# A change to a kernel

A Trainium2 kernel in raw Bass. Each change is traced through the code before it is run; then its result is given, and at the end why.

## The inputs

From the reference program:

~~~python
D_MODEL = 1024
BATCH = 1
SEQ = 512
DEPTH = 2
DEC_BATCH = 8
DEC_SEQ = 4
PAST_LEN = 2048
PAGE_SIZE = 128
N_EVEN = (DEPTH + 1) // 2
N_ODD = DEPTH // 2
EPS = 1e-6
D_FF = ((8 * D_MODEL // 3 + 255) // 256) * 256
POOL_WIDTH = D_MODEL // 4
POOL_WINDOWS = (2, 4, 8, 16)
POOL_GROUPS = len(POOL_WINDOWS)
POOL_GDIM = POOL_WIDTH // POOL_GROUPS
POOL_BUF = max(POOL_WINDOWS) - 1
ML_HEADS = 4
ML_WIDTH = D_MODEL - POOL_WIDTH
ML_DH = ML_WIDTH // ML_HEADS
ML_CHUNK = 64
FORGET_BIAS = 3.0
EVEN_IN = POOL_WIDTH + 4 * ML_WIDTH + 2 * ML_HEADS
NSA_HEADS = 12
HEAD_DIM = 64
NSA_WIDTH = NSA_HEADS * HEAD_DIM
KV_HEADS = 2
GQ = NSA_HEADS // KV_HEADS
KV_W = KV_HEADS * HEAD_DIM
CMP_STRIDE = 16
CMP_BLOCK = 2 * CMP_STRIDE
CMP_LEAD = CMP_BLOCK // CMP_STRIDE - 1
SEL_BLOCK = 64
RATIO = SEL_BLOCK // CMP_STRIDE
SEL_TOPN = 16
WINDOW = 512
Q_BLOCK = 64
CONV_CH = D_MODEL - NSA_WIDTH
CONV_K = 3
ODD_IN = NSA_WIDTH + 6 * KV_W + 3 * NSA_HEADS + 3 * CONV_CH
~~~

The reference program's inputs, by name, type and shape:

~~~text
x_prompt: float32 [1, 512, 1024]
x_sample: float32 [8, 4, 1024]
state_pool: float32 [1, 8, 15, 256]
state_mlstm_c: float32 [1, 8, 4, 192, 192]
state_mlstm_n: float32 [1, 8, 4, 192]
state_mlstm_m: float32 [1, 8, 4]
cache_nsa_kv: float32 [1, 160, 128, 4, 2, 64]
state_win_kv: float32 [1, 8, 512, 2, 2, 64]
state_conv: float32 [1, 8, 2, 256]
page_table: int32 [8, 16]
norm_g: float32 [2, 3, 1024]
final_g: float32 [1024]
w_ffn_in: float32 [2, 2, 1024, 5632]
w_ffn_out: float32 [2, 2, 2816, 1024]
w_in_even: float32 [1, 1024, 3336]
b_gate_even: float32 [1, 8]
w_pool: float32 [1, 4, 64, 64]
pool_scale: float32 [1, 256]
w_out_even: float32 [1, 1024, 1024]
w_in_odd: float32 [1, 1024, 2340]
cmp_pos_w: float32 [1, 2, 32]
cmp_w: float32 [1, 2, 64, 64]
cmp_b: float32 [1, 2, 64]
conv_w: float32 [1, 3, 256]
w_out_odd: float32 [1, 1024, 1024]
~~~

## The kernel

This version passes the check below. Parts that the changes do not touch are left out, as marked.

~~~python
from contextlib import ExitStack
import numpy as np
import concourse.bass as bass
from concourse import mybir
F32 = mybir.dt.float32
F32R = mybir.dt.float32r
I32 = mybir.dt.int32
ALU = mybir.AluOpType
ACT = mybir.ActivationFunctionType
AX = mybir.AxisListType
ds = bass.ds
D = 1024
NK = D // 128
SEQ = 512
# ... lines 15 to 17 left out
T = SEQ + TS
HALF = T // 2
SPLIT = SEQ - HALF
# ... lines 21 to 23 left out
DFF = 2816
NF = DFF // 128
# ... lines 26 to 29 left out
KTILES = 5
# ... lines 31 to 38 left out
STEPS_FFN = NF // 2 + 8
# ... lines 40 to 51 left out
def make_consts():
    parts, at = [], {}
    def put(name, a):
# ... lines 55 to 57 left out
        at[name] = (sum(x.shape[1] for x in parts), full.shape[1])
# ... lines 59 to 63 left out
    put("eps", np.full((128, 1), EPS))
    put("mean", np.full((128, 128), 1.0 / D))
# ... lines 66 to 106 left out
NCONST = CONSTS.shape[1]
# ... lines 108 to 120 left out
class Chain:
    def __init__(self, eng, sem):
        self.eng, self.sem, self.n, self.moving = eng, sem, 0, 0
    def after(self, ins):
        ins.then_inc(self.sem, 1)
        self.n += 1
        self.eng.wait_ge(self.sem, self.n + self.moving)
# ... lines 128 to 135 left out
def trunk(nc, x_prompt, x_sample, state_pool, state_mlstm_c, state_mlstm_n, state_mlstm_m,
          cache_nsa_kv, state_win_kv, state_conv, page_table,
          norm_g, final_g, w_ffn_in, w_ffn_out, w_in_even, b_gate_even, w_pool, pool_scale,
          w_out_even, w_in_odd, cmp_pos_w, cmp_w, cmp_b, conv_w, w_out_odd, consts,
# ... lines 140 to 142 left out
    with ctx:
# ... lines 144 to 146 left out
        def sem(name):
            return ctx.enter_context(nc.semaphore(name))
# ... lines 149 to 161 left out
        h_hi, h_lo = over("h_hi", "h", 0, [128, NK, T]), over("h_lo", "pages_t", 0, [128, NK, T])
        GC = 12
        g_hi = over("g_hi", "arena_t", 0, [128, GC, T])
        g_lo = over("g_lo", "arena_t", GC * T, [128, GC, T])
        w_split = over("w_split", "pages_t", NK * T, [128, 2, 2, 2048])
        h_raw = pages_t[:, NK * T + 8192:NK * T + 8192 + 4 * T].rearrange("p (i t) -> p i t", i=4)
        cst = sb("cst", [128, NCONST])
        vecs = sb("vecs", [128, 64])
        ns = sb("ns", [128, 5 * T])
        pt = sb("pt", [1, NB * NPG], I32)
        ps = ctx.enter_context(nc.psum_tensor("ps", [128, 8, 512], F32))
        def const(name, rows=128):
            a, n = CAT[name]
            return cst[0:rows, a:a + n]
        ident, ones = const("ident"), const("ones")
        gain = lambda r, c: vecs[:, 8 * r + c:8 * r + c + 1]
        V_POOL, V_CONV = 56, 58
# ... lines 179 to 196 stand in the diff
        down_free = sem("down_free")
        hraw_ready, hhi_ready = sem("hraw_ready"), sem("hhi_ready")
        y_flipped, y_copied, y_stored = sem("y_flipped"), sem("y_copied"), sem("y_stored")
        stored = sem("stored")
# ... lines 201 to 207 stand in the diff
        def use_step(pe, n, moved=0):
            pe.wait_ge(weights_in[n % 2], 32 * (n // 2 + 1) + moved)
        def slot(n, *shape):
            v = ring[:, n % 2, 0:int(np.prod(shape))]
            if len(shape) == 2:
                return v.rearrange("p (k n) -> p k n", k=shape[0])
            return v.rearrange("p (a k n) -> p a k n", a=shape[0], k=shape[1])
        def load(sp, n, out_in, moved=0, split=None):
            if split is None:
                sp.wait_ge(step_done, n - 1 + moved)
            elif n >= 2:
                sp.wait_ge(split_lo, split + moved)
# ... lines 220 to 222 left out
        PART = 38
        UP_AT, DOWN_AT = (0, 20), (12, 30)
        def part_views(n, m):
            u = m % 2
            if m < 12 or 20 <= m < 30:
                raw = slot(n, 2, NK, 256)[:, :, :, 128 * u:128 * u + 128]
                hl = [w_split[:, u, i, :].rearrange("p (a k n) -> p a k n", a=2, k=NK) for i in range(2)]
            else:
                k = PASSES[m >= 30][1]
# ... lines 232 to 237 stand in the diff
            after_mixer = f in (1, 3)
            def up(j, at, i4=0, j2=False):
                n = base + j
                v = slot(n, 2, NK, 256)
                load(sp, n, [(v[:, 0], w_in[:, :, ds(at, 256)]),
                             (v[:, 1], w_in[:, :, ds(at + DFF, 256)])],
                     i4, None if j2 else PART * f + 2 * j - 2)
            def down(j, p, at, i4):
                n = base + j
                k0, k = PASSES[p]
                v = slot(n, k, 256)
                load(sp, n, [(v[:, 0:6], w_out[:, k0:k0 + 6, ds(at, 256)]),
                             (v[:, 6:k], w_out[:, k0 + 6:k0 + k, ds(at, 256)])], i4, PART * f + 2 * j - 2)
            for j in range(2):
                up(j, 256 * j, 0, after_mixer)
            with sp.Fori(0, 2) as i:
                for u in range(2):
                    up(2 + u, i * 512 + 512 + 256 * u, i * 4)
            with sp.Fori(0, 2) as i:
                for u in range(2):
                    down(6 + u, 0, i * 512 + 256 * u, i * 4)
            with sp.Fori(0, 2) as i:
                for u in range(2):
                    up(10 + u, i * 512 + 1536 + 256 * u, i * 4)
            up(14, 2560)
            with sp.Fori(0, 2) as i:
                for u in range(2):
                    down(15 + u, 1, i * 512 + 256 * u, i * 4)
        def pe_ffn(pe, f, base):
            r = FFN_NORM[f]
            def product(b, w_hi, w_lo, x_hi, x_lo, first, last):
                for q, (w, v) in enumerate(((w_hi, x_hi), (w_hi, x_lo), (w_lo, x_hi))):
                    for s in range(2):
                        mm = pe.matmul(ps[:, b + s, 0:HALF], w, v[:, HALF * s:HALF * s + HALF],
                                       start=first and q == 0, stop=last and q == 2)
                return mm
            def up(m, i):
                u, c = m % 2, m if m < 12 else m - 8
# ... lines 276 to 286 stand in the diff
                k0, n = PASSES[p]
                _, hi, lo = part_views(base, m)
                pe.wait_ge(split_lo, PART * f + m + 1 + moved)
                c = m - DOWN_AT[p]
                pe.wait_ge(down_free, DOWN_BASE[r] + 10 * p + c + 1 + moved)
# ... lines 292 to 311 stand in the diff
                if p == 0:
                    with pe.Fori(0, 2) as i:
                        for j in range(4):
                            down(DOWN_AT[0] + j, 0, i * 4)
# ... lines 316 to 328 stand in the diff
            n = base + m // 2
            raw, hi, _ = part_views(n, m)
            act.wait_ge(weights_in[n % 2], 32 * (n // 2 + 1) + moved * 32)
            if PART * f + m >= 2:
                act.wait_ge(part_done, PART * f + m - 1 + moved * 4)
            act.copy(hi, raw).then_inc(split_hi, 1)
        def dve_split(dve, f, base, m, i=None):
            moved = 0 if i is None else i
            raw, hi, lo = part_views(base + m // 2, m)
            dve.wait_ge(split_hi, PART * f + m + 1 + moved * 4)
            dve.tensor_tensor(lo, raw, hi.bitcast(F32), ALU.subtract).then_inc(split_lo, 1)
        def dve_first_part(dve, f, base):
            raw, hi, _ = part_views(base, 0)
            dve.wait_ge(weights_in[base % 2], 32 * (base // 2 + 1))
            dve.tensor_copy(hi, raw).then_inc(split_hi, 1)
            dve_split(dve, f, base, 0)
# ... lines 345 to 353 stand in the diff
                    for j in range(4):
                        up(UP_AT[p] + j, i, None)
                for j in range(8, n):
                    up(UP_AT[p] + j, 0, None)
                for j in range(NK):
                    if p == 0 or j < 6:
# ... lines 360 to 377 stand in the diff
            for p, (k0, n) in enumerate(PASSES):
                with dve.Fori(0, 2) as i:
                    for j in range(4):
                        up(UP_AT[p] + j, p, i)
                for j in range(8, n):
                    up(UP_AT[p] + j, p, 0)
                    if j == n - 2:
                        dve.wait_ge(up_free, 24 * f + 2 + k0 + n - 1)
                        dve.sem_inc(down_free, 2)
# ... lines 387 to 396 stand in the diff
                    dve.wait_ge(step_done, base + per * (u + 1) + i * (2 * per))
                    for c in range(2):
                        xs = x[:, ds(i * 4 + 2 * u + c, 1)].rearrange("p a (s t) -> p (a s) t", s=2)
                        add = dve.scalar_tensor_tensor(out=xs, in0=banks(4 * u + 2 * c), scalar=scale,
                                                       in1=xs, op0=ALU.mult, op1=ALU.add)
# ... lines 402 to 487 stand in the diff
            k, m = in_.shape[0], int(np.prod(in_.shape[1:]))
            if k == 128 and m == 128:
# ... lines 490 to 498 stand in the diff
                    pe.wait_ge(x_copied, t - 1)
                    pe.wait_ge(x_taken, t - 1)
                for c in range(NK):
                    mm = flip(pe, ps[:, 2 * (t % 2) + c // 4, 128 * (c % 4):128 * (c % 4) + tok_tile(t)],
# ... lines 503 to 509 stand in the diff
            sp.dma_start(gain_rows[58:64, :], conv_w[0].rearrange("j (c p) -> (j c) p", p=128)).then_inc(inputs_in, 16)
            for t in range(4):
                sp.dma_start(xt[:, t, :], x_prompt[0, 128 * t:128 * t + 128, :]).then_inc(x_in[t], 16)
            sp.dma_start(xt[0:TS, 4, :], x_sample.rearrange("b t n -> (b t) n")).then_inc(x_in[4], 16)
# ... lines 514 to 526 stand in the diff
        def pe_final(pe):
            pe.wait_ge(h_ready, NK * 7)
            for t in range(KTILES):
                w = tok_tile(t)
                if t >= 2:
                    pe.wait_ge(y_copied, t - 1)
                for c in range(NK):
                    mm = flip(pe, ps[0:w, 4 + 2 * (t % 2) + c // 4, 128 * (c % 4):128 * (c % 4) + 128],
                              h[:, c, 128 * t:128 * t + w])
                mm.then_inc(y_flipped, 1)
        def act_final(act):
            for t in range(KTILES):
# ... lines 539 to 541 left out
                act.copy(yt[0:w, t, :].rearrange("p (b n) -> p b n", b=2), ps[0:w, b:b + 2, :]).then_inc(y_copied, 1)
# ... lines 543 to 545 left out
            act.wait_ge(y_stored, 16 * KTILES)
        A, G = Arena(arena_t, A_SIZE), Arena(pages_t, G_SIZE)
        qT, kT, ogT = A.take(6, T), A.take(6, T), A.take(6, T)
        vtok = A.take(KTILES, 768)
        acol, wkcol, dec_b = A.take(KTILES, H4), A.take(KTILES, H4), A.take(H4)
# ... lines 551 to 589 left out
        hot = lambda hd, n: const("onehot4", 4)[:, hd:hd + 1].broadcast_to([4, n])
# ... lines 591 to 596 left out
        esplit_hi, esplit_lo, epart_done, epart_out = (sem(n) for n in (
            "esplit_hi", "esplit_lo", "epart_done", "epart_out"))
# ... lines 599 to 621 left out
        def load_even(sp):
# ... lines 623 to 625 left out
            load(sp, n, [(v[:, :, 0:256], w[:, :, 0:256]), (v[:, :, 256:264], w[:, :, 3328:3336])], 0, PART - 2)
            for i in range(6):
                n = STEP_EVEN + 1 + i
                v = slot(n, NK, 512)
                if i == 0:
                    sp.wait_ge(split_lo, PART)
# ... lines 632 to 643 left out
            with sp.Fori(0, 2) as i:
# ... lines 645 to 659 left out
        def dve_even_first(dve):
            raw, hi, lo = even_part(0)
# ... lines 662 to 664 left out
            dve.tensor_copy(eight(hi[:, :, 0:32]), raws)
            dve.tensor_copy(hi[:, :, 32:36], raw[:, :, 4:8]).then_inc(esplit_hi, 1)
            dve.wait_ge(esplit_hi, 1)
            dve.tensor_tensor(eight(lo[:, :, 0:32]), raws, eight(hi[:, :, 0:32]).bitcast(F32), ALU.subtract)
            dve.tensor_tensor(lo[:, :, 32:36], raw[:, :, 4:8], hi[:, :, 32:36].bitcast(F32), ALU.subtract
                              ).then_inc(esplit_lo, 1)
        def act_even_split(act, m):
            n = STEP_EVEN + m // 2
            raw, hi, _ = even_part(m)
            act.wait_ge(weights_in[n % 2], 32 * (n // 2 + 1))
            if m >= 2:
                act.wait_ge(epart_done, m - 1)
            act.copy(hi, raw).then_inc(esplit_hi, 1)
        def dve_even_split(dve, m):
            raw, hi, lo = even_part(m)
            dve.wait_ge(esplit_hi, m + 1)
            dve.tensor_tensor(lo, raw, hi.bitcast(F32), ALU.subtract).then_inc(esplit_lo, 1)
        def pool_even(po, C):
            po.wait_ge(down_free, DOWN_BASE[1])
# ... lines 684 to 694 left out
            po.wait_ge(h_ready, NK * 2)
# ... lines 696 to 699 left out
            for e, a, b in ((uep, w2p, w4p), (ues, w2s, w4s)):
                v = lambda t, lo, hi: t[..., lo:hi]
# ... lines 702 to 716 left out
            for c in range(2):
                po.tensor_tensor(ms[:, c], ms[:, c], ues[:, c, :, 15:15 + NT], ALU.subtract).then_inc(mixed_ready, 1)
# ... lines 719 to 777 left out
        def pe_out(pe, q, base, u, i, rhs):
            n = base + u
            use_step(pe, n, i * 32)
            pe.wait_ge(down_free, DOWN_BASE[q] + u + 1 + i * 2)
# ... lines 782 to 788 left out
        def pe_even(pe):
            def chunk(m, c, rows_m):
                u = m % 2
                _, hi, lo = even_part(m)
                for k in range(NK):
                    if m == 0:
                        pe.wait_ge(h_ready, NK + k + 1)
# ... lines 796 to 822 left out
            def flip_gates():
# ... lines 824 to 833 left out
                flip(pe, ps[0:NB, 0, 64:68], drow[0:4, 96:104]).then_inc(cols_flip, 1)
# ... lines 835 to 858 left out
            pe.sem_inc(step_done, 7)
# ... lines 860 to 873 left out
        def pe_even_heads(pe):
# ... lines 875 to 905 left out
            def weigh(out, lhs, w):
                for j in range(4):
                    at = 128 * j
                    mm = pe.matmul(out[:, at:at + 128], lhs(j), w[:, at:at + 128], start=(j == 0), stop=True,
                                   skip_group_check=True)
                    if j < 3:
                        o, n = OFF[j]
                        pe.matmul(out[:, at + 128:SEQ], lhs(j), w[:, o:o + n], start=(j == 0), stop=False,
                                  skip_group_check=True)
# ... lines 915 to 1052 left out
        def act_even(act):
# ... lines 1054 to 1056 left out
            act.activation(g_l[0:4], g_e[0:4], ACT.Ln, bias=1.0).then_inc(gl_ready, 1)
            act_even_split(act, 2)
            act.wait_ge(epart_done, 2)
            for c in range(2):
                for s, lo, hi, at in ((0, 0, HALF, 0), (1, 0, SPLIT, HALF)):
                    act.copy(uep[:, c, 15 + at:15 + at + hi - lo], ps[:, 4 + 2 * c + s, lo:hi]).then_inc(u_ready, 1)
                last = ps[:, 5 + 2 * c, SPLIT:HALF]
                act.copy(u_last[:, c, :], last)
                act.copy(ues[:, c, :, 15:15 + NT], last.rearrange("p (b t) -> p b t", b=NB)).then_inc(u_ready, 1)
            act.sem_inc(epart_out, 1)
# ... lines 1067 to 1071 left out
            act.copy(u_rows[0:15, 0], ps[0:15, 5, 0:256]).then_inc(rows_ready, 1)
            act.copy(u_rows[0:TS, 1], ps[0:TS, 6, 0:256]).then_inc(rows_ready, 1)
# ... lines 1074 to 1130 left out
            for hd in range(H4):
# ... lines 1132 to 1137 left out
                act.copy(c_new_p[hd % 2][0:EC + 1], ps[0:EC + 1, 7, 0:2 * DH]).then_inc(cp_ready, 1)
            act.wait_ge(kflip_done, 7)
            act.copy(ktokd[:, 0:512], ps[:, 0, :]).then_inc(ktok_ready, 1)
            act.copy(ktokd[:, 512:768], ps[:, 1, 0:256]).then_inc(ktok_ready, 1)
# ... lines 1142 to 1158 left out
            for n in range(NB * H4):
# ... lines 1160 to 1162 left out
                act.copy(cT[n % 8][0:EC], ps[0:EC, n % 2, 0:2 * DH].rearrange("p (d e) -> p d e", d=2)).then_inc(cT_ready, 1)
                if n == 23:
                    act.wait_ge(cq_done, 4)
                    act.copy(y_tok[0], ps[:, 7, 0:2 * DH]).then_inc(dact_ready, 1)
            act.wait_ge(cq_done, 8)
            act.copy(y_tok[1], ps[:, 2, 0:2 * DH]).then_inc(dact_ready, 1)
        def dve_even(dve, C):
            dve.wait_ge(epart_done, 1)
            dve.wait_ge(ein, 64)
            dve.tensor_scalar(halves(g_i[0:4]), banks(0, 4), b_i[0:4], None, ALU.add).then_inc(gf_ready, 1)
            C.after(dve.tensor_copy(halves(g_f[0:4]), ps[32:36, 0:2, 0:HALF]))
            dve.tensor_scalar(g_f[0:4], g_f[0:4], b_f[0:4], None, ALU.add).then_inc(gf_ready, 1)
# ... lines 1175 to 1202 left out
            dve.tensor_tensor(drow[0:4, 96:104], m0[0:4], Ms[:, :, 3], ALU.subtract).then_inc(gate_rows, 1)
            dve.tensor_scalar(g_wk[0:4, 0:SEQ], g_a[0:4, 0:SEQ], M[:, SEQ - 1:SEQ], None, ALU.subtract).then_inc(gate_rows, 1)
            dve.tensor_tensor(g_wk[0:4, SEQ:T].rearrange("p (b t) -> p b t", b=NB), as_,
                              Ms[:, :, 3].unsqueeze(2).broadcast_to([4, NB, NT]), ALU.subtract).then_inc(gate_rows, 1)
# ... lines 1207 to 1217 left out
            dve.tensor_tensor(wkb[0:TS], wkcol[0:TS, 4].unsqueeze(2).broadcast_to([TS, H4, NB]),
                              const("of_batch", TS).unsqueeze(1).broadcast_to([TS, H4, NB]), ALU.mult).then_inc(cols_ready, 1)
# ... lines 1220 to 1237 left out
            def weighted(hd):
                w = wt[hd % 2]
                dve.wait_ge(w_ready, 4 * hd + 4)
                for b, lo, n in ((0, 0, 512), (1, 512, 512), (2, 1024, 256)):
                    dve.wait_ge(s_done, 3 * hd + b + 1)
                    dve.tensor_tensor(w[:, lo:lo + n], w[:, lo:lo + n], ps[:, b, 0:n], ALU.mult).then_inc(sT_ready, 1)
# ... lines 1244 to 1286 left out
            for n in range(NB * H4):
# ... lines 1288 to 1291 left out
                dve.scalar_tensor_tensor(out=c, in0=c, scalar=dec_s[0:EC, hd, b:b + 1], in1=ps[0:EC, 3 + b % 4, 0:2 * DH],
                                         op0=ALU.mult, op1=ALU.add).then_inc(cn_ready, 1)
            dve.wait_ge(dd_done, 3)
            for hd in range(H4):
                dve.scalar_tensor_tensor(out=nS[0:NB, hd], in0=nS[0:NB, hd], scalar=dec_b[0:NB, hd:hd + 1],
                                         in1=ps[0:NB, hd // 2, DH * (hd % 2):DH * (hd % 2) + DH],
                                         op0=ALU.mult, op1=ALU.add).then_inc(ddve_ready, 1)
# ... lines 1299 to 1302 left out
            dve.sem_inc(down_free, 2)
# ... lines 1304 to 1325 left out
        bias = ns[:, 0:4 * SEQ].rearrange("p (u g k) -> p u g k", u=2, g=2)
# ... lines 1327 to 1407 left out
        def pool_odd(po, C):
            po.wait_ge(h_ready, NK * 5)
# ... lines 1410 to 1414 left out
            for kv in range(2):
                for c in range(9):
                    lo, hi = max(0, 16 * (c - 1)), min(128, 16 * (c - 1) + 32)
                    j = lo - 16 * (c - 1)
                    po.dma_start(cmp_a[lo:hi, kv, c:c + 1],
                                 cmp_pos_w[0, kv, j:j + hi - lo].rearrange("(j o) -> j o", o=1)).then_inc(cm_in, 16)
# ... lines 1421 to 1479 left out
        def pool_queries(po):
# ... lines 1481 to 1488 left out
            def cmp_shift(p):
                po.wait_ge(cs_stats, 2 * p + 1)
                po.tensor_tensor(blocks(p), blocks(p), wide(mc[:, p % 2]), ALU.subtract).then_inc(cs_pool, 1)
# ... lines 1492 to 1545 left out
        def compress(pe, b, at, src, rows_pages, kv, cols):
            pe.matmul(ps[:, b, at:at + cols], ident, zeros[:, 0:cols], start=True, stop=False, skip_group_check=True)
            for p in range(rows_pages):
                lo = 1 if p == 0 else 0
                hi = 8 if p == rows_pages - 1 else 9
# ... lines 1551 to 1554 left out
        def pe_odd(pe):
            pe.wait_ge(h_ready, NK * 5)
# ... lines 1557 to 1585 left out
            for p in range(GQ):
# ... lines 1587 to 1599 left out
                if p % 3 == 2:
                    pe.sem_inc(step_done, 1)
# ... lines 1602 to 1727 left out
        def pe_pair(pe, i, last=False):
# ... lines 1729 to 1771 left out
            pe.matmul(ps[:, 4, 128:128 + NCS], const("same_query"), pcS[:, 0:NCS], start=True, stop=True).then_inc(imp_done, 1)
# ... lines 1773 to 1782 left out
            flip(pe, ps[0:NCS, 5, 0:128], pcS[:, 0:NCS]).then_inc(tp_done, 1)
# ... lines 1784 to 1803 left out
        def act_odd(act):
            for u in range(2):
                act.wait_ge(step_done, STEP_ODD + u + 1)
                for t in range(KTILES):
                    r = tok_tile(t)
                    act.copy(kvtok[0:r, t, 384 * u:384 * u + 384], ps[0:r, (5 * u + t) % 8, 0:384]).then_inc(kv_ready, 1)
# ... lines 1810 to 1812 left out
            for c in range(2):
                act.copy(halves(bgT[:, c]), banks(2 * c)).then_inc(bg_ready, 1)
            act.wait_ge(cg_done, 1)
            for c in range(2):
                act.copy(halves(cgT[:, c]), banks(4 + 2 * c)).then_inc(cg_ready, 1)
            s = HD ** -0.5
            for p in range(GQ):
                b = 4 + 2 * (p % 2)
                act.wait_ge(q_done, p + 1)
                act.mul(qTp[:, p, 0:HALF], ps[:, b, 0:HALF], -s).then_inc(q_ready, 1)
                act.mul(qTp[:, p, HALF:SEQ], ps[:, b + 1, 0:SPLIT], -s).then_inc(q_ready, 1)
                if p == 0:
                    act.wait_ge(zeroed, 8)
                for g in range(2):
                    r = slice(64 * g, 64 * g + 64)
                    act.mul(qB[r, :, 32 * g + 4 * p:32 * g + 4 * p + NT],
                            ps[r, b + 1, SPLIT:HALF].rearrange("p (b t) -> p b t", b=NB), s).then_inc(q_ready, 1)
            act.wait_ge(ktf_done, 1)
            for kt, b in ((ktS, 4), (ktW, 6)):
                act.copy(kt[:, 0:SEQ], ps[:, b, :]).then_inc(kt_ready, 1)
                act.copy(kt[:, SEQ:T], ps[:, b + 1, 0:TS]).then_inc(kt_ready, 1)
            act.wait_ge(prefix_flip, 2)
            act.copy(cvs[:, :, :, 0:2], ps[:, 0, 0:4 * NB].rearrange("p (c b j) -> p c b j", c=2, b=NB)).then_inc(prefix_ready, 1)
# ... lines 1836 to 1840 left out
            act.copy(c_rows[0:2, 0], ps[0:2, 4, 0:256]).then_inc(rows_ready, 1)
            act.copy(c_rows[0:2 * NB, 1], ps[0:2 * NB, 5, 0:256]).then_inc(rows_ready, 1)
            act.wait_ge(kc_done, 1)
            act.wait_ge(cm_in, 16 * 27)
            act.activation(kcT_p, ps[:, 2, 0:32], ACT.Identity, bias=k_bias).then_inc(kc_ready, 1)
# ... lines 1846 to 1850 left out
        def act_queries(act):
# ... lines 1852 to 1858 left out
            for s in range(NU + 5):
# ... lines 1860 to 1862 left out
                if s >= 4 and s - 4 < NU:
# ... lines 1864 to 1867 left out
                    act.copy(probT[s % 2][:, 0, 0:n], ps[:, 4, 0:n]).then_inc(pt_act, 1)
# ... lines 1869 to 1872 left out
                if k == 3 and p < GQ:
                    act.wait_ge(cs_flip, p + 1)
                    act.copy(ptC[:, p % 2], ps[:, 6 + p % 2, 256:512]).then_inc(ptc_ready, 1)
                if k == 4 and p >= 1:
                    act.wait_ge(pv_done, 8 * p)
                    act.copy(oT[:, p - 1, 0:SEQ], ps[:, 6 + (p - 1) % 2, :]).then_inc(o_ready, 1)
        def act_pre(act, i):
            act.wait_ge(sums_done, i + 1)
            act.copy(pre_k.rearrange("p a b n -> p (a b n)"), ps[:, 0, :]).then_inc(sums_ready, 1)
            act.wait_ge(pre_done, i + 2)
            act.copy(preS.rearrange("p a n -> p (a n)"), ps[:, 1, :]).then_inc(pre_ready, 1)
        def act_pair(act, i, last=False):
            act.wait_ge(kc_done, i + 2)
            act.activation(kcS.rearrange("p b n -> p (b n)"), ps[:, 2, 0:256], ACT.Identity, bias=k_bias).then_inc(kc_ready, 1)
            for c in range(5):
# ... lines 1888 to 1891 left out
                act.copy(ktc[c % 2], ps[:, b:b + 2, :]).then_inc(ktc_ready, 1)
# ... lines 1893 to 1896 left out
            for k, (s, m) in enumerate(((sW, 2), (sS, 1))):
                act.wait_ge(negs_ready, i * 2 + k + 1)
                act.activation(s, s, ACT.Exp, bias=mx[:, m:m + 1], accum_out=rs[:, m:m + 1]).then_inc(exps_ready, 1)
# ... lines 1900 to 1902 left out
            for b in range(3):
                act.copy(pT[:, 4 * b:4 * b + 4].rearrange("p t q -> p (t q)"), ps[:, b, :]).then_inc(pTa_ready, 1)
        def dve_odd(dve, C):
            dve.wait_ge(step_done, STEP_ODD + 4)
            dve.wait_ge(cg_ready, 2)
            for c in range(2):
# ... lines 1909 to 1911 left out
                C.after(dve.tensor_tensor(cvs[:, c, :, 2:2 + NT], cgT[:, c, SEQ:T].rearrange("p (b t) -> p b t", b=NB),
                                          ps[:, 2 * c + 1, SPLIT:HALF].rearrange("p (b t) -> p b t", b=NB), ALU.mult))
# ... lines 1914 to 1916 left out
            dve.tensor_tensor(vc_p, ps[:, 3, 0:128], v_bias, ALU.add).then_inc(vc_ready, 1)
# ... lines 1918 to 1921 left out
            dve.sem_inc(pair_free, 1)
            per = 28
            with dve.Fori(0, NB // 2) as i:
                C.loop(i, per, lambda: dve_pair(dve, C, i))
            C.skip(per * (NB // 2 - 1))
            dve.sem_inc(down_free, 2)
            dve_add(dve, 4, STEP_OOUT, 1, 1.0)
        def dve_queries(dve, C):
            ns_ = const("neg_slope")
            slope = lambda p, g: ns_[:, GQ * g + p:GQ * g + p + 1]
            gates = lambda t: t.rearrange("p t (g i a) -> p t g i a", g=2, i=GQ)
            def biases(p):
                for g in range(2):
                    C.after(dve.tensor_scalar(bias[:, p % 2, g], const("dist"), slope(p, g), -1.0, ALU.mult, ALU.mult))
            def scores(s):
# ... lines 1937 to 1941 left out
                for g in range(2):
                    dve.tensor_tensor_reduce(out=prob[s % 6][:, g, 0:n], in0=bias[:, p % 2, g, SEQ - n:SEQ],
                                             in1=ps[:, 2 * (s % 2) + g, 0:n], scale=1.0, scalar=3e38,
                                             op0=ALU.add, op1=ALU.min, accum_out=mn[:, s % 6, g:g + 1]
# ... lines 1946 to 1954 left out
            def cmp_max(p):
                dve.wait_ge(cs_done, 2 * p + 2)
                for g in range(2):
                    at = slice(128 * g, 128 * g + 128)
                    C.after(dve.scalar_tensor_tensor(out=sc_p[:, p % 2, at], in0=const("dist_cmp"), scalar=slope(p, g),
                                                     in1=ps[:, 6 + p % 2, at], op0=ALU.mult, op1=ALU.subtract))
                C.after(dve.tensor_reduce(mc[:, p % 2], sc_p[:, p % 2].rearrange("p (j n) -> p j n", n=32), AX.X, ALU.max))
                dve.tensor_scalar(mc[:, p % 2], mc[:, p % 2], -1e20, None, ALU.max).then_inc(cs_stats, 1)
            def cmp_coef(p):
                c = cc[:, p % 2]
                dve.wait_ge(cs_exp, p + 1)
                C.after(dve.tensor_reduce(c, sc_p[:, p % 2].rearrange("p (j n) -> p j n", n=32), AX.X, ALU.add))
# ... lines 1967 to 1990 left out
        def dve_pair(dve, C, i):
            nsr = const("neg_slope_row")
            dve.tensor_scalar(qP, qB[:, ds(i * 2, 2)], 1.0, None, ALU.mult).then_inc(qP_ready, 1)
            dve.tensor_scalar(eP[0:TS], const("row_token", TS)[:, ds(i * 128, 128)], 1.0, None, ALU.mult).then_inc(qP_ready, 1)
            dve.wait_ge(kc_done, i + 2)
            dve.tensor_tensor(vcS[0:NCS], ps[0:NCS, 3, 0:256].rearrange("p (b n) -> p b n", b=2),
                              v_bias[0:NCS].unsqueeze(1).broadcast_to([NCS, 2, 128]), ALU.add).then_inc(vc_ready, 1)
            pc = pcS[:, 0:NCS]
            dve.wait_ge(scs_done, i + 1)
            C.after(dve.scalar_tensor_tensor(out=pc, in0=const("dist_cmp_s")[:, 0:NCS], scalar=nsr, in1=ps[:, 4, 0:NCS],
                                             op0=ALU.mult, op1=ALU.add))
            C.after(dve.tensor_reduce(mx[:, 0:1], pc, AX.X, ALU.max))
            dve.tensor_scalar(mx[:, 0:1], mx[:, 0:1], -1e20, -1.0, ALU.max, ALU.mult).then_inc(negc_ready, 1)
            def evacuate(c):
                dve.wait_ge(sk_done, i * 5 + c + 1)
                b = ps[:, 2 + c % 2, :]
                if c < 4:
                    e = dve.scalar_tensor_tensor(
                        out=sS[:, 512 * c:512 * c + 512].rearrange("p (b k) -> p b k", b=8),
                        in0=const("dist_blk").unsqueeze(1).broadcast_to([128, 8, 64]), scalar=nsr,
                        in1=b.rearrange("p (b k) -> p b k", b=8), op0=ALU.mult, op1=ALU.add)
                else:
                    e = dve.scalar_tensor_tensor(out=sW[:, 0:512], in0=const("dist_win"), scalar=nsr, in1=b,
                                                 op0=ALU.mult, op1=ALU.add)
# ... lines 2015 to 2024 left out
            dn = const("dist_new")[:, ds(i * TS, TS)]
            dve.sem_inc(waited, 1)
            for s, at, b in ((sS, PAST, 0), (sW, 512, TS)):
                C.after(dve.scalar_tensor_tensor(out=s[:, at:at + TS], in0=dn, scalar=nsr, in1=ps[:, 5, b:b + TS],
                                                 op0=ALU.mult, op1=ALU.add))
            C.after(dve.tensor_tensor(g36, ps[:, 5, 64:64 + 3 * NH].rearrange("p (h c) -> p h c", c=3),
                                      const("row_head").unsqueeze(2).broadcast_to([128, NH, 3]), ALU.mult))
            C.after(dve.tensor_reduce(gs, g36.rearrange("p h c -> p c h"), AX.X, ALU.add))
# ... lines 2033 to 2038 left out
            C.after(dve.tensor_reduce(score[:, 0:NBLK - 1], four[:, 0:NBLK - 1], AX.X, ALU.add))
            C.after(dve.tensor_tensor(score[:, 0:NBLK - 1], score[:, 0:NBLK - 1], four[:, 1:NBLK, 0], ALU.add))
            C.after(dve.memset(score[:, 0:1], 1e30))
            C.after(dve.memset(score[:, NBLK - 2:NBLK], 1e30))
            for src, dst in ((score, score2), (score2, score)):
                dve.sem_inc(waited, 1)
                C.after(dve.max(top8, src))
                dve.sem_inc(waited, 1)
                C.after(dve.match_replace(dst, top8, src, -3e38))
            C.after(dve.tensor_scalar(score2, score, -1e38, -1e30, ALU.is_gt, ALU.mult))
            C.after(dve.tensor_tensor(blk_add, score2, const("blk_base"), ALU.add))
            sb_ = sS[:, 0:PAST].rearrange("p (b k) -> p b k", k=64)
            C.after(dve.tensor_tensor(sb_, sb_, blk_add[:, 0:NBLK - 1].unsqueeze(2).broadcast_to([128, NBLK - 1, 64]), ALU.add))
# ... lines 2052 to 2064 left out
            C.after(dve.scalar_tensor_tensor(out=o_s, in0=ps[:, 6, 128:256], scalar=gs[:, 1:2], in1=o_s,
                                             op0=ALU.mult, op1=ALU.add))
            dve.scalar_tensor_tensor(out=o_s, in0=ps[:, 6, 256:384], scalar=gs[:, 2:3], in1=o_s,
                                     op0=ALU.mult, op1=ALU.add).then_inc(os_ready, 1)
# ... lines 2069 to 2075 left out
            dve.sem_inc(pair_free, 1)
        block = ctx.enter_context(nc.Block())
        @block.sync
        def _(sp):
            sp_load(sp)
            load_ffn(sp, 0, 0)
            load_even(sp)
            sp.wait_ge(cp_stored, 32 * H4)
            load_ffn(sp, 1, STEP_FFN1)
            load_ffn(sp, 2, STEP_FFN2)
            load_odd(sp)
            load_ffn(sp, 3, STEP_FFN3)
# ... lines 2088 to 2099 stand in the diff
            pe_norm(pe, 0)
            pe_ffn(pe, 0, 0)
            pe_norm(pe, 1)
            pe_even(pe)
            pe_norm(pe, 2)
            pe_ffn(pe, 1, STEP_FFN1)
            pe_norm(pe, 3)
            pe_ffn(pe, 2, STEP_FFN2)
            pe_norm(pe, 4)
# ... lines 2109 to 2154 left out
def kernel(**inputs):
# ... lines 2156 to 2161 left out
    for name in _INS + ["consts"]:
        a = CONSTS if name == "consts" else _np.ascontiguousarray(inputs[name])
# ... lines 2164 to 2170 left out
~~~

## The check

Each version is built for the chip and then run in the instruction-level simulator with its race detector on. The run must end, and the outputs must be finite and agree with the reference within bounds. A version can fail by a data race, a semaphore race, a deadlock, NaN or inf, wrong values, a read of memory that it has not written, or a refusal by the build. The simulator fills memory that was never written with NaN and refuses most reads of bytes that still belong to an earlier tile. The race detector takes semaphore waits and drains, with what follows from them, as order. Queue order serves between TensorE's matmuls and transposes, except in the row-tile case below; on another engine it does not order a compute instruction's write after an earlier compute instruction's read, whatever the distance. It also counts as data races, when nothing orders them, two engines on one PSUM bank and 32-partition quadrant, reads included; two matmuls from different row tiles of one tiling mode into one bank and quadrant; and two Pool instructions in which different Q7 cores both read or both write the same 16 partitions, the cores being counted from each operand's start partition. A wait on an engine's compute instruction covers its earlier compute instructions. Most reads of SBUF or PSUM bytes last written under another tensor's name are refused, padding included.

## Change 1, to the kernel above

~~~diff
--- before.py
+++ after.py
@@ -179,18 +179,19 @@
         sq = [ns[:, i * T:(i + 1) * T] for i in (0, 1)]
         sil = [ns[:, i * T:(i + 1) * T] for i in (2, 3)]
         rinv = ns[:, 4 * T:5 * T]
+        sq_sum = h_raw[:, 3]
         def halves(ap):
             return ap.rearrange("p (s t) -> p s t", s=2)
         def banks(b, rows=128):
             return ps[0:rows, b:b + 2, 0:HALF]
-        consts_in, inputs_in = sem("consts_in"), sem("inputs_in")
+        inputs_in = sem("inputs_in")
         x_in = [sem(f"x_in_{t}") for t in range(KTILES)]
         weights_in = [sem("weights_in_0"), sem("weights_in_1")]
         step_done = sem("step_done")
-        vecs_flip, vecs_ready = sem("vecs_flip"), sem("vecs_ready")
+        vecs_ready = sem("vecs_ready")
         x_flipped, x_copied, x_taken = sem("x_flipped"), sem("x_copied"), sem("x_taken")
         sq_ready, sq_used = sem("sq_ready"), sem("sq_used")
-        rms_ready, rinv_ready, h_ready = sem("rms_ready"), sem("rinv_ready"), sem("h_ready")
+        acc_ready, rms_ready, rinv_ready, h_ready = sem("acc_ready"), sem("rms_ready"), sem("rinv_ready"), sem("h_ready")
         split_hi, split_lo = sem("split_hi"), sem("split_lo")
         part_done = sem("part_done")
         sil_ready, up_free, gated_ready = sem("sil_ready"), sem("up_free"), sem("gated_ready")
@@ -201,7 +202,7 @@
         vchain = sem("vchain")
         scratch_stored = sem("scratch_stored")
         n_stored = [0]
-        ghi_ready = sem("ghi_ready")
+        ghi_ready, scaled_ready = sem("ghi_ready"), sem("scaled_ready")
         DOWN_BASE = [0, 20, 26, 46, 66, 72, 92]
         FFN_NORM = (0, 2, 3, 5)
         SPLIT_NORM = (0, 1, 2, 3, 5)
@@ -232,6 +233,10 @@
                 raw = slot(n, k, 256)[:, :, 128 * u:128 * u + 128]
                 hl = [w_split[:, u, i, 0:128 * k].rearrange("p (k n) -> p k n", k=k) for i in range(2)]
             return raw, hl[0], hl[1]
+        def up_bank(m):
+            return 4 * (1 - m % 2) if m < 12 else 4 * (m % 2)
+        def down_bank(c, p):
+            return 2 * (c % 2) + (4, 0)[p]
         def load_ffn(sp, f, base):
             w_in = w_ffn_in[f // 2, f % 2].rearrange("(k p) n -> p k n", p=128)
             w_out = w_ffn_out[f // 2, f % 2].rearrange("(k p) n -> p k n", p=128)
@@ -276,11 +281,15 @@
                 _, hi, lo = part_views(base, m)
                 pe.wait_ge(split_lo, PART * f + m + 1 + i * 4)
                 pe.wait_ge(up_free, 24 * f + c + 1 + i * 4)
+                if m == 1:
+                    pe.wait_ge(rms_ready, r + 1)
                 for k in range(NK):
                     if m == 0:
                         pe.wait_ge(h_ready, NK * r + k + 1)
+                        if k == 6:
+                            pe_mean(pe, r)
                     for ab in range(2):
-                        mm = product(4 * u + 2 * ab, hi[:, ab, k], lo[:, ab, k], h_hi[:, k], h_lo[:, k],
+                        mm = product(up_bank(m) + 2 * ab, hi[:, ab, k], lo[:, ab, k], h_hi[:, k], h_lo[:, k],
                                      k == 0, k == NK - 1)
                 mm.then_inc(part_done, 1)
             def down(m, p, moved):
@@ -292,20 +301,20 @@
                 for k in range(n):
                     if c == 0 and k == n - 1:
                         pe.wait_ge(gated_ready, 24 * f + 2 + k0 + n)
-                    mm = product(2 * (c % 2), hi[:, k], lo[:, k], g_hi[:, k], g_lo[:, k], k == 0, k == n - 1)
+                    mm = product(down_bank(c, p), hi[:, k], lo[:, k], g_hi[:, k], g_lo[:, k], k == 0, k == n - 1)
                 mm.then_inc(part_done, 1)
-            def mean(c, moved):
-                pe.wait_ge(sq_ready, NK * (r + 1) + c + 1 + moved)
-                for s in range(2):
-                    mm = pe.matmul(ps[:, 6 + s, 0:HALF], const("mean"), sq[c % 2][:, HALF * s:HALF * s + HALF],
-                                   start=(c == 0), stop=(c == NK - 1), skip_group_check=True)
-                mm.then_inc(sq_used, 1)
             for p, (k0, n) in enumerate(PASSES):
                 if p == 1:
                     pe.wait_ge(down_free, DOWN_BASE[r] + 10)
-                with pe.Fori(0, n // 4) as i:
-                    for j in range(4):
-                        up(UP_AT[p] + j, i)
+                    with pe.Fori(0, n // 4) as i:
+                        for j in range(4):
+                            up(UP_AT[p] + j, i)
+                else:
+                    for m in range(4):
+                        up(m, 0)
+                    with pe.Fori(1, n // 4) as i:
+                        for j in range(4):
+                            up(4 + j, i - 1)
                 for m in range(n // 4 * 4, n):
                     up(UP_AT[p] + m, 0)
                 pe.wait_ge(gated_ready, 24 * f + 1 + k0 + n)
@@ -316,13 +325,9 @@
                     continue
                 down(DOWN_AT[1], 1, 0)
                 down(DOWN_AT[1] + 1, 1, 0)
-                pe.wait_ge(up_free, 24 * f + 24)
-                mean(0, 0)
                 with pe.Fori(0, 3) as i:
                     for j in range(2):
                         down(DOWN_AT[1] + 2 + j, 1, i * 2)
-                        mean(1 + j, i * 2)
-                mean(7, 0)
             pe.sem_inc(step_done, STEPS_FFN)
         def act_split(act, f, base, m, i=None):
             moved = 0 if i is None else i
@@ -345,9 +350,8 @@
         def act_ffn(act, f, base):
             def up(m, i, nxt):
                 u, c = m % 2, m if m < 12 else m - 8
-                act.wait_ge(part_done, PART * f + m + 1 + i * 4)
-                act.wait_ge(gated_ready, 24 * f + c + 1 + i * 4)
-                act.activation(halves(sil[u]), banks(4 * u), ACT.Silu).then_inc(sil_ready, 1)
+                act.wait_ge(scaled_ready, NF * f + c + 1 + i * 4)
+                act.activation(sil[u], sil[u], ACT.Silu).then_inc(sil_ready, 1)
                 act_split(act, f, base, m + 2, i)
             for p, (k0, n) in enumerate(PASSES):
                 with act.Fori(0, 2) as i:
@@ -360,18 +364,25 @@
                         act_split(act, f, base, DOWN_AT[p] + j + 2)
                     if p == 1:
                         act.wait_ge(down_free, DOWN_BASE[FFN_NORM[f]] + 13 + j)
+                        if f == 1:
+                            act_hi(act, 3, j)
                         square(act, FFN_NORM[f] + 1, j)
         def dve_ffn(dve, f, base):
             r = FFN_NORM[f]
             def up(m, p, i):
                 u, c = m % 2, m if m < 12 else m - 8
                 at = i * 4 + (c - PASSES[p][0])
+                b = up_bank(m)
+                dve.wait_ge(part_done, PART * f + m + 1 + i * 4)
+                dve.tensor_tensor(halves(sil[u]), banks(b), halves(rinv), ALU.mult).then_inc(scaled_ready, 1)
                 dve.wait_ge(sil_ready, NF * f + c + 1 + i * 4)
-                dve.tensor_tensor(halves(sil[u]), halves(sil[u]), banks(4 * u + 2), ALU.mult).then_inc(up_free, 1)
+                dve.tensor_tensor(halves(sil[u]), halves(sil[u]), banks(b + 2), ALU.mult).then_inc(up_free, 1)
                 hi = g_hi[:, ds(at, 1)].rearrange("p a t -> p (a t)")
                 dve.wait_ge(up_free, 24 * f + c + 3 + i * 4)
+                dve.tensor_tensor(sil[u], sil[u], rinv, ALU.mult).then_inc(ghi_ready, 1)
+                dve.wait_ge(ghi_ready, 2 * (NF * f + c) + 1 + i * 8)
                 dve.tensor_scalar(hi, sil[u], 1.0, None, ALU.mult).then_inc(ghi_ready, 1)
-                dve.wait_ge(ghi_ready, NF * f + c + 1 + i * 4)
+                dve.wait_ge(ghi_ready, 2 * (NF * f + c) + 2 + i * 8)
                 dve.tensor_tensor(g_lo[:, ds(at, 1)].rearrange("p a t -> p (a t)"), sil[u], hi.bitcast(F32),
                                   ALU.subtract).then_inc(gated_ready, 1)
                 dve_split(dve, f, base, m + 2, i)
@@ -387,10 +398,14 @@
                 for c in range(NK):
                     m = DOWN_AT[p] + c
                     dve.wait_ge(part_done, PART * f + m + 1)
-                    dve.scalar_tensor_tensor(out=halves(x[:, c]), in0=banks(2 * (c % 2)), scalar=0.5,
+                    dve.scalar_tensor_tensor(out=halves(x[:, c]), in0=banks(down_bank(c, p)), scalar=0.5,
                                              in1=halves(x[:, c]), op0=ALU.mult, op1=ALU.add).then_inc(down_free, 1)
+                    if p == 1 and f == 1:
+                        dve_raw(dve, 3, c)
                     if p == 0 or c < 6:
                         dve_split(dve, f, base, m + 2)
+                    if p == 1 and f == 1:
+                        dve_lo(dve, 3, c)
         def dve_add(dve, q, base, per, scale):
             with dve.Fori(0, 2) as i:
                 for u in range(2):
@@ -402,86 +417,106 @@
                     add.then_inc(down_free, 1)
         FFN_STEP = (0, STEP_FFN1, STEP_FFN2, STEP_FFN3)
         AFTER_FFN = (1, 3, 4, 6)
+        ADDS = [6 if r in AFTER_FFN else 5 for r in range(7)]
+        ADDS_AT = [sum(ADDS[:r]) for r in range(7)]
+        MEAN_BANK = [0 if r in FFN_NORM else 6 for r in range(7)]
         def square(act, r, c):
             if c >= 2:
-                act.wait_ge(sq_used, NK * r + c - 1)
+                act.wait_ge(acc_ready, ADDS_AT[r] + min(max(1, c - 2), ADDS[r]))
             act.activation(sq[c % 2], x[:, c, :], ACT.Square).then_inc(sq_ready, 1)
+        def pool_squares(po, r):
+            for c in range(1, ADDS[r] + 1):
+                po.wait_ge(sq_ready, NK * r + c + 1)
+                if c > 1:
+                    po.wait_ge(acc_ready, ADDS_AT[r] + c - 1)
+                po.tensor_tensor(sq_sum, sq[0] if c == 1 else sq_sum, sq[c % 2], ALU.add).then_inc(acc_ready, 1)
+        def pe_mean(pe, r):
+            n, b = ADDS[r], MEAN_BANK[r]
+            if r > 0:
+                pe.wait_ge(down_free, DOWN_BASE[r])
+            pe.wait_ge(acc_ready, ADDS_AT[r] + n)
+            for c in range(n, NK):
+                v = sq_sum if c == n else sq[c % 2]
+                if c > n:
+                    pe.wait_ge(sq_ready, NK * r + c + 1)
+                for s in range(2):
+                    mm = pe.matmul(ps[:, b + s, 0:HALF], const("mean"), v[:, HALF * s:HALF * s + HALF],
+                                   start=(c == n), stop=(c == NK - 1), skip_group_check=True)
+            mm.then_inc(sq_used, 1)
+        def act_hi(act, r, c):
+            act.wait_ge(hraw_ready, NK * SPLIT_NORM.index(r) + c + 1)
+            act.copy(h_hi[:, c], h_raw[:, c % 3]).then_inc(hhi_ready, 1)
+        def dve_raw(dve, r, c):
+            if c >= 3:
+                dve.wait_ge(h_ready, NK * r + c - 2)
+            dve.tensor_scalar(h_raw[:, c % 3], x[:, c, :], gain(r, c), None, ALU.mult).then_inc(hraw_ready, 1)
+        def dve_lo(dve, r, c):
+            dve.wait_ge(hhi_ready, NK * SPLIT_NORM.index(r) + c + 1)
+            dve.tensor_tensor(h_lo[:, c], h_raw[:, c % 3], h_hi[:, c].bitcast(F32), ALU.subtract).then_inc(h_ready, 1)
         def act_norm(act, r):
             if r == 0:
                 act.wait_ge(x_copied, KTILES)
                 act.wait_ge(x_taken, KTILES)
             if r not in AFTER_FFN:
-                if r > 0:
-                    act.wait_ge(down_free, DOWN_BASE[r])
                 for c in range(NK):
+                    if r > 0:
+                        act.wait_ge(down_free, DOWN_BASE[r] - 3 + c // 2)
+                    act_hi(act, r, c)
                     square(act, r, c)
-            act.wait_ge(sq_used, NK * (r + 1))
-            act.activation(halves(rinv), banks(6 if r in AFTER_FFN else 0), ACT.Sqrt, bias=const("eps")).then_inc(rms_ready, 1)
-            if r in SPLIT_NORM:
-                q = SPLIT_NORM.index(r)
-                for c in range(NK):
-                    act.wait_ge(hraw_ready, NK * q + c + 1)
-                    act.copy(h_hi[:, c], h_raw[:, c % 4]).then_inc(hhi_ready, 1)
-            if r == 1:
-                act.wait_ge(esplit_hi, 1)
-                act_even_split(act, 1)
             if r in FFN_NORM:
                 f = FFN_NORM.index(r)
                 act.wait_ge(split_hi, PART * f + 1)
                 act_split(act, f, FFN_STEP[f], 1)
+            act.wait_ge(sq_used, r + 1)
+            act.activation(halves(rinv), banks(MEAN_BANK[r]), ACT.Sqrt, bias=const("eps")).then_inc(rms_ready, 1)
+            if r == 1:
+                for c in range(NK):
+                    act_hi(act, r, c)
+                act.wait_ge(esplit_hi, 1)
+                act_even_split(act, 1)
         def pe_norm(pe, r):
-            if r in AFTER_FFN:
-                return
-            if r > 0:
-                pe.wait_ge(down_free, DOWN_BASE[r])
-            else:
-                pe.wait_ge(x_copied, KTILES)
-                pe.wait_ge(x_taken, KTILES)
-            for c in range(NK):
-                pe.wait_ge(sq_ready, NK * r + c + 1)
-                for s in range(2):
-                    mm = pe.matmul(ps[:, s, 0:HALF], const("mean"), sq[c % 2][:, HALF * s:HALF * s + HALF],
-                                   start=(c == 0), stop=(c == NK - 1))
-                mm.then_inc(sq_used, 1)
+            if r not in FFN_NORM:
+                pe_mean(pe, r)
         def dve_norm(dve, r):
             if r in FFN_NORM:
                 f = FFN_NORM.index(r)
                 if r > 0:
                     dve.wait_ge(down_free, DOWN_BASE[r])
                     dve.wait_ge(scratch_stored, (f + 1) // 2)
+                dve.sem_inc(up_free, 2)
+                dve.sem_inc(gated_ready, 2)
                 dve_first_part(dve, f, FFN_STEP[f])
+                if r == 0:
+                    dve.wait_ge(vecs_ready, 1)
+                    dve.wait_ge(x_copied, KTILES)
+                    dve.wait_ge(x_taken, KTILES)
+                if r != 3:
+                    for c in range(NK + 1):
+                        if c < NK:
+                            dve_raw(dve, r, c)
+                        if c >= 1:
+                            dve_lo(dve, r, c - 1)
+                dve_split(dve, f, FFN_STEP[f], 1)
             if r == 1:
                 dve.wait_ge(down_free, DOWN_BASE[r])
                 dve_even_first(dve)
             dve.wait_ge(rms_ready, r + 1)
-            if r in FFN_NORM:
-                dve.sem_inc(up_free, 2)
-                dve.sem_inc(gated_ready, 2)
-            if r == 0:
-                dve.wait_ge(vecs_ready, 1)
             dve.reciprocal(rinv, rinv).then_inc(rinv_ready, 1)
             dve.wait_ge(rinv_ready, r + 1)
-            if r not in SPLIT_NORM:
+            if r in (4, 6):
                 for c in range(NK):
                     dve.scalar_tensor_tensor(out=h[:, c, :], in0=x[:, c, :], scalar=gain(r, c), in1=rinv,
                                              op0=ALU.mult, op1=ALU.mult).then_inc(h_ready, 1)
-                return
-            q = SPLIT_NORM.index(r)
-            for c in range(NK + 2):
-                if c < NK:
-                    if c >= 4:
-                        dve.wait_ge(h_ready, NK * r + c - 3)
-                    dve.scalar_tensor_tensor(out=h_raw[:, c % 4], in0=x[:, c, :], scalar=gain(r, c), in1=rinv,
-                                             op0=ALU.mult, op1=ALU.mult).then_inc(hraw_ready, 1)
-                if c >= 2:
-                    dve.wait_ge(hhi_ready, NK * q + c - 1)
-                    dve.tensor_tensor(h_lo[:, c - 2], h_raw[:, (c - 2) % 4], h_hi[:, c - 2].bitcast(F32),
-                                      ALU.subtract).then_inc(h_ready, 1)
             if r == 1:
+                for c in range(NK + 1):
+                    if c < NK:
+                        if c >= 3:
+                            dve.wait_ge(h_ready, NK * r + c - 2)
+                        dve.scalar_tensor_tensor(out=h_raw[:, c % 3], in0=x[:, c, :], scalar=gain(r, c), in1=rinv,
+                                                 op0=ALU.mult, op1=ALU.mult).then_inc(hraw_ready, 1)
+                    if c >= 1:
+                        dve_lo(dve, r, c - 1)
                 dve_even_split(dve, 1)
-                return
-            f = FFN_NORM.index(r)
-            dve_split(dve, f, FFN_STEP[f], 1)
         xt = arena_t[:, 0:KTILES * D].rearrange("p (t n) -> p t n", t=KTILES)
         gain_rows = pages_t[0:64, G_SIZE - 128:G_SIZE]
         def flip(pe, out, in_):
@@ -490,9 +525,8 @@
                 return pe.transpose(out, in_, ident)
             return pe.matmul(out, in_, ident[0:k, 0:k], start=True, stop=True)
         def pe_load(pe):
-            pe.wait_ge(consts_in, 16)
-            pe.wait_ge(inputs_in, 64)
-            flip(pe, ps[:, 7, 0:64], gain_rows[0:64, :]).then_inc(vecs_flip, 1)
+            pe.wait_ge(inputs_in, 80)
+            flip(pe, ps[:, 7, 0:64], gain_rows[0:64, :]).then_inc(x_flipped, 1)
             for t in range(KTILES):
                 pe.wait_ge(x_in[t], 16)
                 if t >= 2:
@@ -503,7 +537,7 @@
                               xt[0:tok_tile(t), t, 128 * c:128 * c + 128])
                 mm.then_inc(x_flipped, 1)
         def sp_load(sp):
-            sp.dma_start(cst[:, :], consts).then_inc(consts_in, 16)
+            sp.dma_start(cst[:, :], consts).then_inc(inputs_in, 16)
             sp.dma_start(gain_rows[0:48, :], norm_g.rearrange("l s (c p) -> (l s c) p", p=128)).then_inc(inputs_in, 16)
             sp.dma_start(gain_rows[48:56, :], final_g.rearrange("(c p) -> c p", p=128)).then_inc(inputs_in, 16)
             sp.dma_start(gain_rows[56:58, :], pool_scale[0].rearrange("(c p) -> c p", p=128)).then_inc(inputs_in, 16)
@@ -514,13 +548,13 @@
         def copy_x(eng, copy, lo, done):
             for t in range(KTILES):
                 w = tok_tile(t)
-                eng.wait_ge(x_flipped, t + 1)
+                eng.wait_ge(x_flipped, t + 2)
                 copy(x[:, lo:lo + 4, 128 * t:128 * t + w],
                      ps[:, 2 * (t % 2) + lo // 4, :].rearrange("p (c t) -> p c t", c=4)[:, :, 0:w]).then_inc(done, 1)
         def act_load(act):
             copy_x(act, act.copy, 0, x_copied)
         def dve_load(dve):
-            dve.wait_ge(vecs_flip, 1)
+            dve.wait_ge(x_flipped, 1)
             dve.tensor_copy(vecs[:, :], ps[:, 7, 0:64]).then_inc(vecs_ready, 1)
             copy_x(dve, dve.tensor_copy, 4, x_taken)
         yt = xt
@@ -2088,12 +2122,18 @@
         @block.gpsimd
         def _(po):
             C = Chain(po, gchain)
+            pool_squares(po, 0)
+            pool_squares(po, 1)
             pool_even(po, C)
             po.wait_ge(stored, 16 * n_stored[0])
             po.sem_inc(scratch_stored, 1)
+            for r in (2, 3, 4):
+                pool_squares(po, r)
             pool_odd(po, C)
             po.wait_ge(stored, 16 * n_stored[0])
             po.sem_inc(scratch_stored, 1)
+            pool_squares(po, 5)
+            pool_squares(po, 6)
         @block.tensor
         def _(pe):
             pe_load(pe)
~~~

### Trace

1. Hunks in order.
- Aliases and semaphores: `sq_sum = h_raw[:, 3]`; `consts_in` and `vecs_flip` go; `acc_ready` and `scaled_ready` come.
- `up_bank`, `down_bank`: PSUM banks of FFN up parts and down parts.
- `pe_ffn`: new banks, a `rms_ready` wait at m == 1, `pe_mean` inside m == 0, the first four parts of pass 0 unrolled, the interleaved `mean` removed.
- `act_ffn.up`: Silu reads `sil[u]` instead of PSUM; waits on `part_done` and `gated_ready` go.
- `act_ffn` tail: `act_hi(act, 3, j)` for f == 1.
- `dve_ffn.up`: two multiplies by `rinv`, `ghi_ready` counted by two.
- `dve_ffn` tail: `dve_raw(dve, 3, c)` and `dve_lo(dve, 3, c)` for f == 1.
- Norm functions: Pool sums squares, PE averages the rest, h is split before rinv is known, ring of `h_raw` shrinks from four to three.
- Load: `x_flipped` also counts the vecs flip; `inputs_in` goes to 80.
- gpsimd block: `pool_squares(po, r)` for r = 0 to 6.

2. Load. `inputs_in` gets consts, norm_g, final_g, pool_scale, conv_w: five times 16 is 80, which PE waits for. The vecs flip raises `x_flipped` to 1, tile t to t + 2, and `copy_x` waits t + 2. All increments come from PE in order. Closed.

3. Do the square sums count right? `ADDS` is 5,6,5,6,6,5,6, and Pool runs r in order 0 to 6. With n = 5, Pool sums chunks 0 to 5 and PE adds `sq_sum`, `sq[0]` (6), `sq[1]` (7). With n = 6, Pool takes 0 to 6 and PE adds chunk 7. `square` at c = 2 needs add 1 (chunks 0 and 1), at c = 4 add 2 (chunk 2), at c = 7 add 5 (chunk 5). Each slot is consumed before it is overwritten. The next norm's c = 0 and 1 follow ACT's own `sq_used` wait at r + 1. Pool's in-place add waits `acc_ready` of its predecessor.

4. Is `sq_sum` free? Slot 3 leaves the ring, since every index is now `c % 3`. At r = 2 and 5 Pool's first write follows `sq_ready`, from ACT after `act_hi`, after `hraw_ready`, after DVE's waits on `down_free` and `scratch_stored`. At r = 1, `pool_even` waits `h_ready` 16, which follows the mean. Lines 684 to 694, which run before that wait, are left out; no guess is made at them. `pool_odd` opens with `h_ready` NK * 5. Nothing printed collides.

5. Banks. m = 0 uses 4 to 7, and the mean in the middle of it uses 0 and 1, so the groups share no bank. m = 1 uses 0 to 3 and waits `rms_ready`, after ACT's read of 0 and 1. In pass 0, m = 10 uses 4 to 7 and m = 11 uses 0 to 3. Down c = 0 and 1 use 4 and 6, released by `sem_inc(down_free, 2)` after part 10's `up_free`. Before m = 20 (banks 0 to 3, last used by m = 11) PE has passed `gated_ready` 24f + 14, which covers part 11's DVE reads. m = 21 on 4 to 7 follows `down_free` DOWN_BASE + 10. In pass 1, m = 28 uses 0 to 3 and down uses 0 and 2: the same release. Closed.

6. Does PE, ACT or DVE hang at r = 0? ACT alternates `act_hi(c)` and `square(c)`; DVE's raw(c) waits lo(c - 3), which needs only `act_hi(c - 3)`. PE at k = 6 needs `acc_ready` 5 and `sq_ready` 8, neither of which needs PE. ACT issues its split of part 1 before waiting for `sq_used`, so DVE's `dve_split` 1 can finish before its `rms_ready` wait. For r = 2, `down_free` 23 + c // 2 runs 23 to 26, matching one increment per two chunks after `sem_inc` 2. No cycle.

7. `dve_ffn.up`: Silu's wait on `gated_ready` is gone, so what orders DVE's new write of `sil[u]` at c after the `g_lo` read at c - 2? At c - 1 DVE waits `ghi_ready` 2(c - 1) + 1, an increment by a DVE instruction issued after that read; a wait on an engine's compute instruction covers its earlier compute instructions. Ordered. Within one part, the product by bank b + 2 is followed by a wait on `up_free` c + 3, then the rinv multiply by a wait on `ghi_ready`, then hi by another. Every same-engine dependency there has a wait. Silu itself is linear in neither factor, and gets a * rinv; the gate is scaled after: arithmetic is right.

8. The f == 1 tail on DVE, c = 0. Issue order:
`dve.wait_ge(part_done, PART * f + m + 1)`
`dve.scalar_tensor_tensor(out=halves(x[:, c]), ... ).then_inc(down_free, 1)`
`dve_raw(dve, 3, c)`, which is `dve.tensor_scalar(h_raw[:, c % 3], x[:, c, :], gain(r, c), ...)`.
The second reads all T columns of `x[:, 0]` that the first has just written. What lies between? In `dve_raw`, `if c >= 3: dve.wait_ge(h_ready, ...)` is skipped at c = 0, 1, 2. No wait on `down_free` by DVE stands there; only ACT waits for it, at DOWN_BASE + 13 + j.

9. Does a later c escape? At c = 3 the wait is `h_ready` 24 + 1, raised by `dve_lo(3, 0)`, issued three trips before the add of c = 3. At c = 7 it is `h_ready` 29, from lo of chunk 4. Both increments come from instructions older than the add, so they do not cover it. All eight chunks are unordered.

10. Does the queue order it? The Trainium skill's VectorE page says the drain between Vector instructions does not make a same-engine read after write safe: without a semaphore the tail of a freshly written tile was read stale. The check takes only waits and drains as order off TensorE. At r = 0 DVE waits its own `x_taken` before `dve_raw`, and at r = 2 and 5 `down_free` DOWN_BASE[r]; only r = 3 has no such wait. So the write and read of `x[:, c]` race.

11. Remaining in that tail: ACT's `act_hi(3, j)` overwrites `h_hi` after `down_free` 39 + j, after PE's last up part; `dve_lo` waits `hhi_ready`. The DVE split of part m + 2 needs ACT's split, issued before ACT's `down_free` wait. No hang there.

12. Weighing. Banks, counts, ring slots and progress hold on the printed lines. The one fault is the unguarded read of `x[:, c]` after its update in the second FFN's last pass, present on every schedule. The forecast is a data race report on `x` between two VectorE instructions.

Verdict before the run: it fails with a data race (chance of passing: 6 in 100).

### Result

The version failed with a data race.

~~~text
RaceCondition: Single-core race (core 0)
READ(x) without proper synchronization with prior op WRITE(x) which is DVE instruction #546, but this READ is only synchronized with DVE instructions through #544.
Prior Instruction I-20340 : DVE TensorScalarPtr wait:S[part_done]>=69 out=[dt.float32@x_set:[[4352, 128], [1, 544]]] in=[dt.float32@ps_set:[[4096, 128], [512, 2], [1, 272]], 0.5, dt.float32@x_set:[[4352, 128], [1, 544]]] op0=AluOpType.mult reverse0=False op1=AluOpType.add reverse1=False apply_transpose=False is_tensor_scalar_addr=False is_scalar_tensor_tensor=True is_tensor_tensor_scan=False negate_second_output=False  update:S[down_free]++1
Current Instruction I-20341 : DVE TensorScalarPtr out=[dt.float32@pages_t_set+12544:[[16384, 128], [1, 544]]] in=[dt.float32@x_set:[[4352, 128], [1, 544]], dt.float32@vecs_set+24:[[64, 128], [1, 1]]] op0=AluOpType.mult reverse0=False op1=AluOpType.bypass reverse1=False apply_transpose=False is_tensor_scalar_addr=False is_scalar_tensor_tensor=False is_tensor_tensor_scan=False negate_second_output=False  update:S[hraw_ready]++1
~~~

## Trying a fix

Steps 8 to 10 found this fault. `part_done` >= 69 is 38 + 30 + 1, the add of chunk 0; `vecs` + 24 is `gain(3, 0)`. DVE instruction #546 lacks a wait before `dve_raw(dve, 3, c)` reads `x`. A repair supplies its `down_free` count, for every chunk.

~~~diff
--- before.py
+++ after.py
@@ -402,4 +402,5 @@
                                              in1=halves(x[:, c]), op0=ALU.mult, op1=ALU.add).then_inc(down_free, 1)
                     if p == 1 and f == 1:
+                        dve.wait_ge(down_free, DOWN_BASE[r] + 13 + c)
                         dve_raw(dve, 3, c)
                     if p == 0 or c < 6:
~~~

Before the add of chunk c, `down_free` stands at 26 + 10 + 2 + c, so the wait for `DOWN_BASE[r] + 13 + c`, 39 + c, is met exactly by that add, as in ACT's own wait. The increment is issued before the wait, so no deadlock arises. The other direct reads of `x` already follow waits. The remaining risk is a fault in left-out lines, such as Pool's early use of `sq_sum`; a pass is much the likelier outcome. Chance of passing: 87 in 100.

The patched version passed the check.

The run confirms that the wait closes this race and that no second fault shows in the check; the patched version was not run on a chip. The patch cures the fault and keeps the whole change. The wait asks for the update of the chunk that `dve_raw` reads next, and for no later one.

## Why change 1 failed

The check's rule decides: only waits and drains order, and DVE queue order does not. Before the change, norm 3 read `x` after DVE's own `dve.wait_ge(down_free, DOWN_BASE[r])` in `dve_norm`, at 46, which covers all eight updates, and also after `rms_ready`.

On a chip, not run. The Trainium skill's VectorE page says the drain does not make such a read safe. Its stale cases are a `[P,1]` scalar and a read of only the tail. A full 544-column read reaches the tail later, so harm is unclear.

The trace in hindsight. Step 8 found the unguarded pair, step 9 extended it to all eight chunks, and step 10 decided it by the missing wait. The message itself shows only c = 0.

Step 8 is false in "only ACT waits for it": PE's down part for chunk c + 2 waits for the same count, DOWN_BASE + 10 + (c + 2) + 1, which is 39 at c = 0. That gives DVE no order, so the finding stands.

Step 1 says too broadly that h is split before `rinv` is known. That holds for the norms in `FFN_NORM`; at r = 1 `dve_norm` still multiplies by `rinv` before the split. The finding does not rest on it.

Step 4 left lines 684 to 694 open. The patched version keeps the rest of the change and passes, so the check found no fault in the banks, the square sums, slot 3 or the `sil` ordering. The trace named no second fault.

To carry over. When a change moves a read from behind a wait to directly after a VectorE write of the same bytes, check for a drain, or for a wait that covers that write: one on its own increment, or on one that covers it too, such as that of a later VectorE compute instruction. Recount any slot-reuse wait nearby, since it may cover only older instructions.
